# A change to a kernel

A Trainium2 kernel in raw Bass. Each change is traced through the code before it is run; then its result is given, and at the end why.

## The inputs

From the reference program:

~~~python
D_MODEL = 1024
BATCH = 1
SEQ = 256
DEPTH = 2
GRID_W = 64
CTX_LEN = 256
EPS = 1e-6
ROPE_THETA = 10000.0
Q_BLOCK = 128
D_MIX = D_MODEL
DA_HEADS = 4
DA_QK = 32
DA_V = 2 * DA_QK
DA_WIDTH = DA_HEADS * DA_V
DA_IN = 2 * DA_HEADS * 2 * DA_QK + DA_HEADS * DA_V
SSD_HEADS = 8
SSD_P = 64
SSD_INNER = SSD_HEADS * SSD_P
SSD_GROUPS = 2
SSD_STATE = 64
SSD_CONV = 3
SSD_CHUNK = 128
SSD_CONV_DIM = SSD_INNER + 2 * SSD_GROUPS * SSD_STATE
SSD_IN = SSD_INNER + SSD_CONV_DIM + 2 * SSD_HEADS
MLA_HEADS = 4
MLA_Q_RANK = 256
MLA_KV_RANK = 128
MLA_NOPE = 64
MLA_ROPE = 32
MLA_V = 64
MLA_WIDTH = MLA_HEADS * MLA_V
MLA_IN = MLA_Q_RANK + MLA_KV_RANK + MLA_ROPE
MLA_SCALE = (MLA_NOPE + MLA_ROPE) ** -0.5
IN_WIDTH = DA_IN + SSD_IN + MLA_IN
N_EXPERTS = 16
N_GROUPS = 4
TOP_K = 2
D_EXPERT = 512
kernel_name = 'hybrid_dit_diffattn_ssd_mla_moe'
~~~

The reference program's inputs, by name, type and shape:

~~~text
x: float32 [1, 256, 1024]
c: float32 [1, 1024]
ctx: float32 [1, 256, 1024]
c_ctx: float32 [1024]
norm_mix_g: float32 [2, 1024]
norm_ffn_g: float32 [2, 1024]
w_mod: float32 [2, 1024, 6144]
b_mod: float32 [2, 6144]
w_in: float32 [2, 1024, 2480]
w_out: float32 [2, 1024, 1024]
da_lambda: float32 [2, 4, 32]
da_subln_g: float32 [2, 64]
ssd_conv_w: float32 [2, 3, 768]
ssd_conv_b: float32 [2, 768]
ssd_dt_bias: float32 [2, 2, 8]
ssd_a_log: float32 [2, 2, 8]
ssd_d: float32 [2, 8]
ssd_norm_g: float32 [2, 512]
mla_q_norm_g: float32 [2, 256]
mla_kv_norm_g: float32 [2, 128]
mla_w_uq: float32 [2, 256, 384]
mla_w_ukv: float32 [2, 128, 512]
router_w: float32 [1024, 16]
router_bias: float32 [16]
exp_w_gate: float32 [2, 16, 1024, 512]
exp_w_up: float32 [2, 16, 1024, 512]
exp_w_down: float32 [2, 16, 512, 1024]
final_norm_g: float32 [1024]
~~~

## The kernel

This version passes the check below. Parts that the changes do not touch are left out, as marked.

~~~python
import math
from contextlib import ExitStack
import numpy as np
import concourse.bass as bass
from concourse import mybir
ALU = mybir.AluOpType
ACT = mybir.ActivationFunctionType
F32 = mybir.dt.float32
I32 = mybir.dt.int32
BF16 = mybir.dt.bfloat16
PARTS = 3
AX = mybir.AxisListType
P = 128
DM = 1024
KT = DM // P
NCTX, NLAT = 256, 256
T = NCTX + NLAT
TT = T // P
DEPTH = 2
GRID_W = 64
EPS = 1e-6
DA_H, DA_QK, DA_V = 4, 32, 64
SSD_H, SSD_P, SSD_N, SSD_INNER = 8, 64, 64, 512
QR, KVR = 256, 128
NOPE, ROPE = 64, 32
HD = NOPE + ROPE
IN_W = 2480
COL_QK, COL_V, COL_Z, COL_X, COL_BC, COL_DT = 0, 512, 768, 1280, 1792, 2048
NE, NG, DE = 16, 4, 512
DA_SCALE = DA_QK ** -0.5
MLA_SCALE = HD ** -0.5
V_BMOD, V_GMIX, V_GFFN, V_CONVW, V_CONVB, V_QG, V_KVG, V_SSDG, V_SUBG, V_FING, V_CCTX, V_C, NVEC = (
    0, 48, 56, 64, 82, 88, 90, 91, 95, 96, 104, 112, 120)
NVECS = (NVEC, V_FING)
V_GATE_MIX, V_GATE_FFN = 16, 40
B_DTB, B_ALOG, B_D, B_LAM, B_RB, NB = 0, 16, 32, 40, 168, 184
C_ID, C_MF, C_MB, C_ROT, C_COS, C_SIN, C_MROT, C_MCOS, C_MSIN, C_PE, C_PG, C_IOTA, C_TOK, NCONST = (
    0, 128, 256, 384, 512, 768, 1024, 1152, 1408, 1664, 1680, 1684, 1812, 1816)
RING = 4
SLOT = 4096
PER_EXPERT = 3
GROUP = 4
GATHERS = 4
MOD_BANK = 7
DEPTH_GROUPS = 3
MOD_PARTS = [(l, g, kk) for l in range(DEPTH) for g in range(DEPTH_GROUPS) for kk in range(5)]
LAG_OUT, LAG_NORM, LAG_TURN, LAG_PLACE = 7, 8, 9, 10
STEPS = NE // GROUP - 1
NOWHERE = 4096
def shape_constants():
# ... lines 51 to 61 left out
    rows = NLAT // GRID_W
    row = np.repeat(np.arange(rows), GRID_W).astype(np.float32)
    col = np.tile(np.arange(GRID_W), rows).astype(np.float32)
    nf = DA_QK // 4
    inv = np.float32(10000.0) ** (-np.arange(nf, dtype=np.float32) / np.float32(nf))
    ang = np.concatenate([row[:, None] * inv, col[:, None] * inv], axis=-1)
    cos, sin = np.cos(ang).T, np.sin(ang).T
    for m in range(P):
# ... lines 70 to 80 left out
def lam_init(layer):
    return 0.8 - 0.6 * math.exp(-0.3 * layer)
def attention_units(layer):
    return [(kind, t, hh, NCTX if P * t < NCTX else T)
            for t in range(0 if layer == 0 else NCTX // P, TT) for kind in ("da", "ml") for hh in range(DA_H)]
def state_steps(layer):
    return [(0, 0, 1), (1, 1, 0), (0, 1, 2), (1, 0, 3), (0, 2, 3), (1, 3, 2)]
def chunk_place(kind, n):
    if kind == 2:
        return PER_EXPERT * n + 4 if n < NE - 1 else PER_EXPERT * NE - 1
    return kind if n == 0 else PER_EXPERT * n - 1 + kind
CHUNK_AT = {chunk_place(kind, n): (kind, n) for kind in range(3) for n in range(NE)}
def head_part(s, lag):
    g, rest = divmod(s - lag, DA_H)
    return g if rest == 0 and g >= 0 else None
def z_after(layer, n):
    tiles = {1: 0, 3: 1, 5: 2} if layer == 0 else {1: 2, 3: 3}
    return tiles.get(n)
class Tally:
    def __init__(self, sem):
        self.sem, self.n = sem, 0
    def by(self, instruction):
        instruction.then_inc(self.sem, 1)
        self.n += 1
        return self.n
def hybrid_dit_kernel(nc, consts, x, c, ctx, c_ctx, norm_mix_g, norm_ffn_g, w_mod, b_mod, w_in, w_out, da_lambda,
                      da_subln_g, ssd_conv_w, ssd_conv_b, ssd_dt_bias, ssd_a_log, ssd_d, ssd_norm_g, mla_q_norm_g,
                      mla_kv_norm_g, mla_w_uq, mla_w_ukv, router_w, router_bias, exp_w_gate, exp_w_up, exp_w_down,
                      final_norm_g, out):
    with ExitStack() as stack:
        def sb(name, *shape, dtype=F32):
            return stack.enter_context(nc.sbuf_tensor(name, list(shape), dtype))
        sems = {}
        def S(name, layer=None):
            key = name if layer is None else f"{name}_{layer}"
            if key not in sems:
                sems[key] = stack.enter_context(nc.semaphore(key))
            return sems[key]
        FIRST_T = [0, 2]
# ... lines 120 to 132 left out
        gain = sb("gain", P, DEPTH, 2, KT, 2)
        wuq = sb("wuq", P, 2, DA_H * HD)
        wukv = sb("wukv", P, 512)
        rw = sb("rw", P, KT, NE)
        rstd = sb("rstd", P, T)
        small = sb("small", P, 64)
# ... lines 139 to 149 left out
        def take(n, where=None):
            a = at[0] if where is None else where
            if where is None:
                at[0] += n
            return arena[:, a:a + n]
# ... lines 155 to 194 left out
        hid_t = take(DE, moe_at + 9 * DM).rearrange("p (f s) -> p f s", s=P)
        counts_at = moe_at + 7 * DM + 512 + 192
        tri_bf, ones_bf = (take(P // 2, counts_at + 64 * i).bitcast(BF16) for i in range(2))
        chosen_bf = take(TT * NE // 2, counts_at + 128).bitcast(BF16).rearrange("p (t e) -> p t e", e=NE)
        u_tok = y_tok2
        vecrows = take(DEPTH * P, moe_at).rearrange("p (l n) -> p l n", l=DEPTH)
        tok = y_tok
        squares = take(KT * T, 0).rearrange("p (k t) -> p k t", t=T)
        u_rows = [nc.dram_tensor(f"u_rows{l}", (T - P * FIRST_T[l], DM), F32, kind="Internal").ap() for l in range(DEPTH)]
        y_rows = [nc.dram_tensor(f"y_rows{l}", (2 * T, DM), F32, kind="Internal").ap() for l in range(DEPTH)]
        ps = stack.enter_context(nc.psum_tensor("ps", [P, 8, 512], F32))
        chunks = []
        for g in range(3):
            chunks += [("mod", 0, g, k) for k in range(4)]
            if g == 0:
                chunks += [("in", 0, n, 0) for n in ("x", "bcv", "dtm", "qk", "z")]
        chunks += [("mod", 1, g, k) for g in range(3) for k in range(4)]
        chunks += [("out", 0, n, 0) for n in range(2)]
        moe_base = [len(chunks)]
        after = [("in", 1, n, 0) for n in ("x", "bcv", "dtm", "qk", "z")] + [("out", 1, n, 0) for n in range(2)]
        second = len(chunks) + NE * PER_EXPERT
        moe_base.append(second + len(after))
        ring_at = {k: i for i, k in enumerate(chunks)}
        ring_at.update({k: second + i for i, k in enumerate(after)})
        landed = [[S(f"ring_landed{s}", l) for s in range(RING)] for l in range(DEPTH)]
        def landed_sem(i):
            return landed[int(i >= second)][i % RING]
        pairs = [i for k, i in ring_at.items() if k[2] == "bcv"]
        def landed_count(i):
            start = second if i >= second else 0
            return 16 * sum(2 if j in pairs else 1 for j in range(start, i + 1) if j % RING == i % RING)
        IN_COLS = {"x": (COL_X, 512), "qk": (COL_QK, 512), "z": (COL_Z, 512), "dtm": (COL_DT, 432)}
        def first_column(layer, name, m):
            return P * FIRST_T[layer] if (name, m) in (("xbc", 5), ("lat", 0), ("lat", 1)) else 0
        def squares_of(name):
            return squares if name.endswith("ffn") else u
        NORMS = ["0mix", "0ffn", "1mix", "1ffn", "final"]
        eights = {n: 8 * i for i, n in enumerate(NORMS)}
        squares_base = dict(zip(NORMS, (0, 8, 16, 16 + TT - FIRST_T[0], 24 + TT - FIRST_T[0])))
        ready_base = dict(zip(NORMS, (0, 16, 32, 48, 56)))
        units0 = len(attention_units(0))
        def ut_count(layer, t, half):
            return 2 * (TT * layer + t - FIRST_T[layer]) + half
        entry = {}
        released = {}
        filled, evacuated = S("bank_filled"), S("bank_evacuated")
        vec_loads, bcast_loads = [], []
        for row, n, src in ((V_BMOD, 48, b_mod), (V_GMIX, 8, norm_mix_g), (V_GFFN, 8, norm_ffn_g),
                            (V_CONVW, 18, ssd_conv_w.rearrange("l a n -> l (a n)")), (V_CONVB, 6, ssd_conv_b),
                            (V_QG, 2, mla_q_norm_g), (V_KVG, 1, mla_kv_norm_g), (V_SSDG, 4, ssd_norm_g)):
            vec_loads.append((vecrows[row:row + n, :, :], src.rearrange("l (r p) -> r l p", p=P)))
        for a in range(2):
            vec_loads.append((vecrows[V_SUBG:V_SUBG + 1, :, 64 * a:64 * a + 64],
                              da_subln_g.rearrange("l (r p) -> r l p", r=1)))
        for row, src in ((V_FING, final_norm_g), (V_CCTX, c_ctx), (V_C, c[0])):
            vec_loads.append((vecrows[row:row + 8, 0, :], src.rearrange("(r p) -> r p", p=P)))
        for l in range(DEPTH):
            for at_b, n, src in ((B_DTB, 16, ssd_dt_bias[l].rearrange("a n -> (a n)")),
                                 (B_ALOG, 16, ssd_a_log[l].rearrange("a n -> (a n)")),
                                 (B_D, 8, ssd_d[l]), (B_LAM, 128, da_lambda[l].rearrange("a n -> (a n)")),
                                 (B_RB, 16, router_bias)):
                bcast_loads.append((bcast[:, l, at_b:at_b + n], src.partition_broadcast(P)))
        n_vec_dmas, n_bcast_dmas = len(vec_loads), len(bcast_loads) + 1
        block = stack.enter_context(nc.Block())
        def alone(engine):
            engine.sem_inc(S("carriers"), 1)
        @block.tensor
        def _(pe):
            def wait_chunk(key):
                i = ring_at[key]
                pe.wait_ge(landed_sem(i), landed_count(i))
                return ring[:, i % RING, :]
            def open_bank(name):
                i = len(entry)
                entry[name] = i
                if i >= 2:
                    pe.wait_ge(evacuated, i - 1)
                return ps[:, i % 2, :]
            def close_bank(last):
                last.then_inc(filled, 1)
            def read_back(name):
                pe.wait_ge(evacuated, entry[name] + 1)
            def tr(dst, src):
                n = src.shape[0]
                return nc.tensor.transpose(dst, src, ident[0:n, 0:n])
            def modulation(part):
                l, g, kk = part
                group = DEPTH_GROUPS * l + g
                bank = ps[:, MOD_BANK, :]
                if kk == 4:
                    pe.wait_ge(S("modrow_ready"), group + 1)
                    for s in range(4):
                        last = tr(bank[:, P * s:P * s + P], modrow[:, P * s:P * s + P])
                    last.then_inc(S("mod_turned"), 1)
                    return
                if kk == 0 and group:
                    pe.wait_ge(S("mod_placed"), group)
                w = wait_chunk(("mod", l, g, kk)).rearrange("p (k n) -> p k n", k=2)
                for k2 in range(2):
                    k = 2 * kk + k2
                    for j in range(4):
                        last = nc.tensor.matmul(bank[32 * j:32 * j + 32, :], cond[:, k, :],
                                                w[:, k2, 512 * j:512 * j + 512], start=(k == 0), stop=(k == 7),
# ... lines 298 to 300 left out
            def spare(n):
                for k in range(mod_done[0], min(mod_done[0] + n, len(MOD_PARTS))):
                    modulation(MOD_PARTS[k])
                mod_done[0] += n
            mod_done = [0]
            def mean_square(name, ready, src, n, c0):
                bank = open_bank(name)
                for k in range(n):
                    pe.wait_ge(ready[0], ready[1] + k + 1)
                    last = nc.tensor.matmul(bank[:, 0:T - c0], ones_mean[:, :], src[:, k, c0:T], start=(k == 0),
                                            stop=(k == n - 1))
                close_bank(last)
            def norm_mean(name, c0):
                pe.wait_ge(S("squares_summed"), NORMS.index(name) + 1)
                bank = open_bank(f"ms{name}")
                close_bank(nc.tensor.matmul(bank[:, 0:T - c0], ones_mean[:, :], rstd[:, c0:T], start=True, stop=True))
            def feature_major(name, w, n, c0, ready=None, width=P, row=0):
                bank = open_bank(name)
                for k in range(KT):
                    if ready is not None:
                        pe.wait_ge(S("u_ready"), ready + 2 * (k + 1))
                    last = nc.tensor.matmul(bank[row:row + width, 0:T - c0], w[:, k, n:n + width], u[:, k, c0:T],
                                            start=(k == 0), stop=(k == KT - 1))
                close_bank(last)
# ... lines 325 to 331 left out
            def in_chunk(l, n):
                width = 432 if n == "dtm" else 512
                w = wait_chunk(("in", l, n, 0))
                return w[:, 0:KT * width].rearrange("p (k n) -> p k n", n=width)
            def free_chunk(key, name):
                released[ring_at[key]] = (filled, entry[name] + 1)
            def project(l):
                first = FIRST_T[l]
                w = in_chunk(l, "x")
                for m in range(4):
                    feature_major(f"xbc{l}{m}", w, P * m, 0, ready_base[f"{l}mix"] if m == 0 else None)
                free_chunk(("in", l, "x", 0), f"xbc{l}3")
                w = in_chunk(l, "bcv")
                for m in range(2):
                    feature_major(f"xbc{l}{4 + m}", w, P * m, first_column(l, "xbc", 4 + m))
                for i in range(2):
                    token_major(f"v{l}{i}", w, 256, 256, [2 * i, 2 * i + 1])
                free_chunk(("in", l, "bcv", 0), f"v{l}1")
                w = in_chunk(l, "dtm")
                for m in range(3):
                    feature_major(f"lat{l}{m}", w, 16 + P * m, first_column(l, "lat", m))
                bank = open_bank(f"kr{l}")
                for k in range(KT):
                    for col, row in ((0, 0), (16 + QR + KVR, NOPE)):
                        last = nc.tensor.matmul(bank[row:row + ROPE, :], w[:, k, col:col + ROPE], u[:, k, :],
                                                start=(k == 0), stop=(k == KT - 1), tile_position=(0, row))
                close_bank(last)
                free_chunk(("in", l, "dtm", 0), f"kr{l}")
            def turn_steps(l):
                read_back(f"kr{l}")
                bank = open_bank(f"dt{l}")
                for t in range(TT):
                    last = tr(bank[:, 16 * t:16 * t + 16], rstd[0:16, P * t:P * t + P])
                close_bank(last)
            def project_qk(l, m):
                feature_major(f"qk{l}{m}", in_chunk(l, "qk"), P * m, 0 if m >= 2 or l == 0 else NCTX)
                if m == 3:
                    free_chunk(("in", l, "qk", 0), f"qk{l}3")
            def project_z(l, t):
                token_major(f"z{l}{t}", in_chunk(l, "z"), 0, 512, [t])
                if t == TT - 1:
                    free_chunk(("in", l, "z", 0), f"z{l}{TT - 1}")
            def latents_mean(l):
                c0 = P * FIRST_T[l]
                mean_square(f"cqms{l}", (S("latent_sq"), 3 * l), latent_sq, 2, c0)
                mean_square(f"ckvms{l}", (S("latent_sq"), 3 * l + 2), latent_sq[:, 2:3, :], 1, 0)
            def latents_up(l):
                c0 = P * FIRST_T[l]
                pe.wait_ge(S("wu_landed"), 32 * (l + 1))
                pe.wait_ge(S("latent_normed"), 3 * l + 3)
                for hh in range(DA_H):
                    bank = open_bank(f"qm{l}{hh}")
                    for m in range(2):
                        last = nc.tensor.matmul(bank[0:HD, 0:T - c0], wuq[:, m, HD * hh:HD * hh + HD],
                                                latent[:, m, c0:T], start=(m == 0), stop=(m == 1))
                    close_bank(last)
                for hh in range(DA_H):
                    bank = open_bank(f"km{l}{hh}")
                    close_bank(nc.tensor.matmul(bank[0:NOPE, :], wukv[:, P * hh:P * hh + NOPE], latent[:, 2, :],
                                                start=True, stop=True))
                wv = wukv[:, :].rearrange("p (h n) -> p h n", n=P)[:, :, NOPE:P]
                for i in range(2):
                    bank = open_bank(f"vm{l}{i}")
                    for j in range(2):
                        t = 2 * i + j
                        last = nc.tensor.matmul(bank[:, 256 * j:256 * j + 256].rearrange("p (h n) -> p h n", h=4),
                                                latent[:, 2, P * t:P * t + P], wv,
                                                start=True, stop=True)
                    close_bank(last)
            def rotate(l):
                for m in range(4):
                    if m == 2 and l == 0:
                        project_z(l, TT - 1)
                    read_back(f"qk{l}{m}")
                    bank = open_bank(f"qkrot{l}{m}")
                    close_bank(nc.tensor.matmul(bank[:, 0:NLAT], cst[:, C_ROT:C_ROT + P], qk[:, m, NCTX:T],
                                                start=True, stop=True))
                for hh in range(DA_H):
                    read_back(f"qm{l}{hh}")
                    bank = open_bank(f"qmrot{l}{hh}")
                    close_bank(nc.tensor.matmul(bank[0:HD, 0:NLAT], cst[0:HD, C_MROT:C_MROT + HD],
                                                qm[0:HD, hh, NCTX:T], start=True, stop=True))
                    spare(1)
                read_back(f"kr{l}")
                bank = open_bank(f"krrot{l}")
                close_bank(nc.tensor.matmul(bank[NOPE:HD, 0:NLAT],
                                            cst[NOPE:HD, C_ROT + NOPE:C_ROT + HD], km[NOPE:HD, 0, NCTX:T],
                                            start=True, stop=True))
                spare(1)
            def scan_start(l):
                pe.wait_ge(S("xbc_ready"), 6 * l + 6)
                for t in range(TT):
                    bank = open_bank(f"xs{l}{t}")
                    for m in range(4):
                        last = tr(bank[:, P * m:P * m + P], xbc[:, m, P * t:P * t + P])
                    close_bank(last)
# ... lines 428 to 486 left out
            def y_transposes(l, t, count):
                pe.wait_ge(S("y_normed", l), count)
                bank = open_bank(f"yT{l}{t}")
                for m in range(4):
                    last = tr(bank[:, P * m:P * m + P], y_acc[:, P * m:P * m + P])
                close_bank(last)
# ... lines 493 to 563 left out
            def router(l):
                c0 = P * FIRST_T[l]
                bank = open_bank(f"logits_t{l}")
                for k in range(KT):
                    pe.wait_ge(S("u_ready"), ready_base[f"{l}ffn"] + (2 if l == 0 else 1) * (k + 1))
                    last = nc.tensor.matmul(bank[0:NE, 0:T - c0], rw[:, k, :], u[:, k, c0:T], start=(k == 0),
                                            stop=(k == KT - 1))
                close_bank(last)
# ... lines 572 to 650 left out
                    def turn_hidden(q, n):
                        pe.wait_ge(S("hid_ready", l), p * NE + q * GROUP + (n + 1))
                        for f in range(4):
                            last = tr(ps[:, 5, P * f:P * f + P], hid[:, P * f:P * f + P])
                        last.then_inc(S("hid_turned", l), 1)
# ... lines 656 to 677 left out
            def add_experts(l):
                for i, t in enumerate(range(FIRST_T[l], TT)):
                    pe.wait_ge(S("y_combined", l), i + 1)
                    for half in range(2):
                        bank = open_bank(f"y{l}{t}{half}")
                        for m in range(4):
                            k = 4 * half + m
                            last = tr(bank[:, P * m:P * m + P], y_tok[:, t, P * k:P * k + P])
                        close_bank(last)
            pe.wait_ge(S("const_landed"), 16 * (1 + n_vec_dmas))
            pe.wait_ge(S("ones_ready"), 2)
            bank = open_bank("vecs")
            for l in range(DEPTH):
                last = tr(bank[:, P * l:P * l + NVECS[l]], vecrows[0:NVECS[l], l, :])
            close_bank(last)
            for t in range(TT):
# ... lines 694 to 737 left out
        def _(dve):
            step = Tally(S("vector_step"))
            read = Tally(evacuated)
            def link(ins):
                dve.wait_ge(step.sem, step.by(ins))
            def claim(name):
                assert read.n == entry[name], (name, read.n, entry[name])
                dve.wait_ge(filled, read.n + 1)
                return ps[:, read.n % 2, :]
            def emptied(ins):
                read.by(ins)
            def own_read():
                dve.wait_ge(read.sem, read.n)
# ... lines 751 to 772 left out
            def spare(n):
                for k in range(mod_done[0], min(mod_done[0] + n, len(MOD_PARTS))):
                    modulation(MOD_PARTS[k])
                mod_done[0] += n
# ... lines 777 to 787 left out
            def norm(name, c0):
                bank = claim(f"ms{name}")
                emptied(ts(rstd[:, c0:T], bank[:, 0:T - c0], EPS, None, ALU.add))
                if name == "0mix":
                    spare(5)
                dve.wait_ge(S("rstd_ready"), NORMS.index(name) + 1)
                for k in range(KT):
                    tt(u[:, k, c0:T], h[:, k, c0:T], rstd[:, c0:T], ALU.mult).then_inc(S("u_scaled"), 1)
# ... lines 796 to 814 left out
            def take_steps(l):
                bank = claim(f"dt{l}")[:, 0:64].rearrange("p (t d h) -> p d t h", t=TT, d=2)
                emptied(tt(sc[:, 0, :].rearrange("p (d t h) -> p d t h", d=2, t=TT), bank,
                           bcast[:, l, B_DTB:B_DTB + 16].rearrange("p (d h) -> p d h", d=2).unsqueeze(2)
                           .to_broadcast([P, 2, TT, SSD_H]), ALU.add))
            def take_qk(l, m):
                c0 = 0 if m >= 2 or l == 0 else NCTX
                emptied(v.tensor_copy(qk[:, m, c0:T], claim(f"qk{l}{m}")[:, 0:T - c0]))
            def take_z(l, t):
                emptied(v.tensor_copy(z[:, t, :], claim(f"z{l}{t}")))
            def latents_mean(l):
                c0 = P * FIRST_T[l]
                bank = claim(f"cqms{l}")
                emptied(ts(r_lat[:, 0, c0:T], bank[:, 0:T - c0], DM / QR, EPS, ALU.mult, ALU.add))
                bank = claim(f"ckvms{l}")
                emptied(ts(r_lat[:, 1, :], bank, DM / KVR, EPS, ALU.mult, ALU.add))
# ... lines 831 to 838 left out
            def latents_up(l):
                c0 = P * FIRST_T[l]
                for hh in range(DA_H):
                    emptied(v.tensor_copy(qm[0:HD, hh, c0:T], claim(f"qm{l}{hh}")[0:HD, 0:T - c0]))
                for hh in range(DA_H):
                    emptied(v.tensor_copy(km[0:NOPE, hh, :], claim(f"km{l}{hh}")[0:NOPE, :]))
                for i in range(2):
                    emptied(v.tensor_copy(v_ml[:, 2 * i:2 * i + 2, :],
                                          claim(f"vm{l}{i}").rearrange("p (t n) -> p t n", n=256)))
            def rope(dst, bank, cos, sin, r):
                emptied(tt(rope_tmp[r, :], bank[r, 0:NLAT], sin[r, :], ALU.mult))
                link(tt(dst, dst, cos[r, :], ALU.mult))
                own_read()
                link(tt(dst, dst, rope_tmp[r, :], ALU.add))
            def rotate(l):
                cos, sin = cst[:, C_COS:C_COS + NLAT], cst[:, C_SIN:C_SIN + NLAT]
# ... lines 855 to 866 left out
            def steps_start(l):
                stt(sc[:, 1, :], sc[:, 0, :], -1.0, sc[:, 0, :], ALU.mult, ALU.max).then_inc(S("dt_abs"), 1)
            def steps_one(l):
                dve.wait_ge(S("dt_exp"), 2 * l + 1)
                ts(sc[:, 3, :], sc[:, 2, :], 1.0, None, ALU.add).then_inc(S("dt_u"), 1)
# ... lines 872 to 918 left out
            def scan_tiles(l):
                first = FIRST_T[l]
                for i, t in enumerate(range(first, TT)):
# ... lines 922 to 942 left out
                    dve.wait_ge(S("y_summed", l), i + 1)
                    for d, dst in ((1, y_two), (0, y_acc)):
                        last = tt(dst.rearrange("p (g h n) -> p g h n", g=2, h=4),
                                  ps[:, 5:7, 256 * d:256 * d + 256].rearrange("p g (h n) -> p g h n", h=4),
                                  sc[:, 3, 32 * d + 8 * t:32 * d + 8 * t + 8].rearrange("p (g h) -> p g h", g=2)
# ... lines 948 to 957 left out
            def y_norm(l, t):
                i = t - FIRST_T[l]
                dve.wait_ge(S("y_gated", l), i + 1)
                dve.wait_ge(S("y_squared", l), i + 1)
                ts(y_acc, y_acc, small[:, 0:1], None, ALU.mult).then_inc(S("y_normed", l), 1)
            def y_turned(l, t):
                bank = claim(f"yT{l}{t}")
                for m in range(4):
                    last = ts(u[:, 2 + m, P * t:P * t + P], bank[:, P * m:P * m + P],
                              vec[:, l, V_SSDG + m:V_SSDG + m + 1], None, ALU.mult)
                emptied(last)
# ... lines 969 to 1072 left out
                def g4(ap):
                    return ap.rearrange("p t (g e) -> p t g e", g=NG)
# ... lines 1075 to 1141 left out
            def experts(l):
                tiles = range(FIRST_T[l], TT)
                nt = len(tiles)
                iota = cst[:, C_IOTA:C_IOTA + P]
                dve.wait_ge(S("passes_ready"), l + 1)
                dve.sem_inc(S("y_scaled", l), 1)
                n_more = v.value_load(passes[0:1, l:l + 1], min_val=0, max_val=TT - 1)
                with dve.Fori(0, n_more + 1) as p:
                    dve.wait_ge(S("scatters_ended", l), p * (NE + 1) + 1)
                    alone(dve)
                    with dve.Fori(0, NE // GROUP) as q:
                        for j in range(GROUP):
                            for i, t in enumerate(tiles):
                                ts(onehot[:, j * nt + i, :], iota, pos[:, t, bass.ds(q * GROUP + j, 1)], None,
                                   ALU.is_equal).then_inc(S("onehot_ready", l), 1)
                        dve.wait_ge(S("lists_summed", l), p * (NE // GROUP) + q + 1)
                        sums = small[:, 48:48 + 3 * GROUP].rearrange("p (j c) -> p j c", c=3)
                        v.tensor_reduce(sums, ps[:, 4, 0:3 * PARTS * GROUP].rearrange(
                            "p (j s c) -> p j c s", s=PARTS, c=3), AX.X, ALU.add).then_inc(S("parts_summed", l), 1)
                        dve.wait_ge(S("parts_summed", l), p * (NE // GROUP) + q + 1)
                        here = bass.ds(q * GROUP, GROUP)
                        ts(row_in[:, here], sums[:, :, 0], float(NOWHERE), None, ALU.add)
                        ts(row_out[:, here], sums[:, :, 1], float(NOWHERE), None, ALU.add)
                        v.tensor_copy(gate_list[:, here], sums[:, :, 2]).then_inc(S("lists_ready", l), 1)
                    ts(pos[:, FIRST_T[l]:TT, :], pos[:, FIRST_T[l]:TT, :], -float(P), None,
                       ALU.add).then_inc(S("pos_moved", l), 1)
                    dve.wait_ge(S("pos_moved", l), p + 1)
                    def hidden(q, n):
                        dve.wait_ge(S("silu_done", l), p * NE + q * GROUP + (n + 1))
                        dve.wait_ge(S("up_done", l), p * NE + q * GROUP + (n + 1))
                        tt(hid, silu_g, ps[:, 2 * (n % 2) + 1, :], ALU.mult).then_inc(S("hid_ready", l), 1)
                    def scale(q, n):
                        dve.wait_ge(S("down_done", l), p * NE + q * GROUP + (n + 1))
                        dve.wait_ge(S("scatters_ended", l), p * (NE + 1) + q * GROUP + (n + 1))
                        ts(y_slots[:, n % 2, :].rearrange("p (b n) -> p b n", b=2), ps[:, 6:8, :],
                           gate_list[:, bass.ds(q * GROUP + n, 1)], None, ALU.mult).then_inc(S("y_scaled", l), 1)
                    hidden(0, 0)
                    with dve.Fori(0, STEPS) as q:
                        for n in range(GROUP):
                            hidden(q, n + 1)
                            scale(q, n)
                    for n in range(STEPS * GROUP, NE - 1):
                        hidden(0, n + 1)
                        scale(0, n)
                    scale(0, NE - 1)
# ... lines 1187 to 1197 left out
            link(v.reciprocal(small[:, 32:48], small[:, 32:48]))
            tt(cond[:, :, 0:2].rearrange("p k c -> p c k"), vec[:, 0, V_CCTX:V_CCTX + 16].rearrange(
                "p (c k) -> p c k", c=2), small[:, 32:48].rearrange("p (c k) -> p c k", c=2),
               ALU.mult).then_inc(S("cond_ready"), 1)
# ... lines 1202 to 1205 left out
            for k in range(KT):
                add_square("0mix", 0, k)
            dve.wait_ge(S("bcast_landed"), 16 * n_bcast_dmas)
            for l in range(DEPTH):
                norm(f"{l}mix", 0)
# ... lines 1211 to 1239 left out
        def _(act):
            a = nc.scalar.activation
            step = Tally(S("scalar_step"))
            def link(ins):
                act.wait_ge(step.sem, step.by(ins))
            def wait_evac(name):
                act.wait_ge(evacuated, entry[name] + 1)
            def rsqrt(dst, src, sem, scale=1.0, bias=0.0):
                link(a(dst, src, ACT.Ln, scale=scale, bias=bias))
                a(dst, dst, ACT.Exp, scale=-0.5).then_inc(sem, 1)
            def norm(name, c0, source, gains, shifts):
                if name in ("1mix", "final"):
                    for t in range(TT if name == "1mix" else NLAT // P):
                        t = t if name == "1mix" else NCTX // P + t
                        wait_evac(f"{source}{t}1")
                        cols = slice(P * t, P * t + P)
                        a(u[:, :, cols], h[:, :, cols], ACT.Square).then_inc(S("squares"), 1)
                for k in range(KT if name not in ("1mix", "final") else 0):
                    wait_evac("h31" if source is None else f"{source}{k}")
                    a(squares_of(name)[:, k, c0:T], h[:, k, c0:T], ACT.Square).then_inc(S("squares"), 1)
                wait_evac(f"ms{name}")
                rsqrt(rstd[:, c0:T], rstd[:, c0:T], S("rstd_ready"))
                if gains is not None:
                    act.wait_ge(S("gain_ready"), gains[0])
                for k in range(KT):
                    act.wait_ge(S("u_scaled"), eights[name] + k + 1)
                    if gains is None:
                        a(u[:, k, c0:T], u[:, k, c0:T], ACT.Identity,
                          scale=vec[:, 0, V_FING + k:V_FING + k + 1]).then_inc(S("u_ready"), 1)
                    else:
                        for s in range(c0 // NCTX, 2):
                            cols = u[:, k, NCTX * s:NCTX * s + NCTX]
                            a(cols, cols, ACT.Identity, scale=gains[1][:, k, s:s + 1],
                              bias=shifts[:, k, s:s + 1]).then_inc(S("u_ready"), 1)
# ... lines 1274 to 1288 left out
            def latents_mean(l):
                c0 = P * FIRST_T[l]
                wait_evac(f"cqms{l}")
                rsqrt(r_lat[:, 0, c0:T], r_lat[:, 0, c0:T], S("r_lat_ready"))
                wait_evac(f"ckvms{l}")
                rsqrt(r_lat[:, 1, :], r_lat[:, 1, :], S("r_lat_ready"))
            def steps(l):
                act.wait_ge(S("dt_abs"), l + 1)
                a(sc[:, 2, :], sc[:, 1, :], ACT.Exp, scale=-1.0).then_inc(S("dt_exp"), 1)
                link(a(sc[:, 7, 0:16], bcast[:, l, B_ALOG:B_ALOG + 16], ACT.Exp))
                act.wait_ge(S("dt_u"), l + 1)
                a(sc[:, 6, :], sc[:, 3, :], ACT.Ln).then_inc(S("dt_exp"), 1)
# ... lines 1301 to 1345 left out
            def experts(l):
                f = FIRST_T[l]
                wait_evac(f"logits{l}")
                lg, aff = rt[:, 0, f:TT, :], rt[:, 1, f:TT, :]
                a(aff, lg, ACT.Exp, scale=-1.0).then_inc(S("logits_exp"), 1)
                for t in range(f, TT):
                    for half in range(2):
                        act.wait_ge(S("ut_turned"), ut_count(l, t, half) + 1)
                        nc.scalar.copy(u_tok[:, t, 512 * half:512 * half + 512],
                                       ps[:, 2 + half, :]).then_inc(S("ut_taken"), 1)
                    if t == TT - 1:
                        break
                    act.wait_ge(S("ut_taken"), ut_count(l, t, 1) + 1)
                    act.dma_start(u_rows[l][P * (t - f):P * (t - f) + P, :], u_tok[:, t, :]).then_inc(
                        S("u_stored", l), 16)
                act.wait_ge(S("passes_ready"), l + 1)
                n_more = nc.scalar.value_load(passes[0:1, l:l + 1], min_val=0, max_val=TT - 1)
                with act.Fori(0, n_more + 1) as p:
                    def copy_x(q, n, half):
                        act.wait_ge(S("x_turned", l), p * (2 * NE) + q * (2 * GROUP) + (2 * n + half + 1))
                        nc.scalar.copy(x_t[:, n % 2, 4 * half:4 * half + 4, :],
                                       ps[:, 4, :].rearrange("p (k s) -> p k s", s=P)).then_inc(S("x_t_ready", l), 1)
                    def silu(q, n):
                        act.wait_ge(S("gate_done", l), p * NE + q * GROUP + (n + 1))
                        a(silu_g, ps[:, 2 * (n % 2), :], ACT.Silu).then_inc(S("silu_done", l), 1)
                    def copy_hidden(q, n):
                        act.wait_ge(S("hid_turned", l), p * NE + q * GROUP + (n + 1))
                        nc.scalar.copy(hid_t, ps[:, 5, :].rearrange("p (f s) -> p f s", s=P)).then_inc(
                            S("hid_t_ready", l), 1)
                    def step(q, n):
                        silu(q, n + 1)
                        if n + 2 < NE:
                            copy_x(q, n + 2, 0)
                            copy_x(q, n + 2, 1)
                        copy_hidden(q, n + 1)
                    copy_x(0, 0, 0)
                    copy_x(0, 0, 1)
                    silu(0, 0)
                    copy_x(0, 1, 0)
                    copy_x(0, 1, 1)
                    copy_hidden(0, 0)
                    with act.Fori(0, STEPS) as q:
                        for n in range(GROUP):
                            step(q, n)
                    for n in range(STEPS * GROUP, NE - 1):
                        step(0, n)
                act.wait_ge(S("all_scattered", l), 1)
                for t in range(f, TT):
                    for k, dst in enumerate((y_tok, y_tok2)):
                        act.dma_start(dst[:, t, :], y_rows[l][T * k + P * t:T * k + P * t + P, :]).then_inc(
                            S(f"y_back{t}", l), 16)
            act.dma_start(cst[:, :], consts).then_inc(S("const_landed"), 16)
            for dst, src in vec_loads:
                act.dma_start(dst, src).then_inc(S("const_landed"), 16)
            def load_up(l):
                act.dma_start(wuq[:, :, :], mla_w_uq[l].rearrange("(k p) n -> p k n", p=P)).then_inc(S("wu_landed"), 16)
                act.dma_start(wukv[:, :], mla_w_ukv[l]).then_inc(S("wu_landed"), 16)
            wait_evac("vecs")
            a(small[:, 32:48], vec[:, 0, V_CCTX:V_CCTX + 16], ACT.Exp, scale=-1.0).then_inc(S("cond_exp"), 1)
            for dst, src in bcast_loads:
                act.dma_start(dst, src).then_inc(S("bcast_landed"), 16)
            act.dma_start(rw[:, :, :], router_w.rearrange("(k p) e -> p k e", p=P)).then_inc(S("bcast_landed"), 16)
            load_up(0)
            gain_count = {(0, 0): 1, (0, 1): 2, (1, 0): 3, (1, 1): 4}
            for l in range(DEPTH):
                norm(f"{l}mix", 0, None if l == 0 else "y0", (gain_count[(l, 0)], gain[:, l, 0]), mod[:, l, 0:8, :])
                project(l)
                steps(l)
                latents_mean(l)
                scan(l)
                attention(l)
                if l == 0:
                    load_up(1)
                norm(f"{l}ffn", P * FIRST_T[l], f"mix{l}", (gain_count[(l, 1)], gain[:, l, 1]), mod[:, l, 24:32, :])
                experts(l)
            norm("final", NCTX, "y1", None, None)
        @block.gpsimd
        def _(pool):
            g = nc.gpsimd
            def hb(ap):
                return ap.unsqueeze(2).to_broadcast([P, SSD_H, SSD_P])
            def xs(t):
                return xbc[:, 0:4, P * t:P * t + P].rearrange("p m (a n) -> p m a n", a=2)
            def xb(ap):
                return ap.rearrange("p (m a) -> p m a", a=2).unsqueeze(3).to_broadcast([P, 4, 2, SSD_P])
            def experts(l):
                pool.sem_inc(S("scatters_ended", l), 1)
                pool.wait_ge(S("ut_taken"), ut_count(l, TT - 1, 1) + 1)
                g.dma_start(u_rows[l][P * (TT - 1 - FIRST_T[l]):P * (TT - FIRST_T[l]), :],
                            u_tok[:, TT - 1, :]).then_inc(S("scattered", l), 16)
                pool.wait_ge(S("passes_ready"), l + 1)
                n_more = g.value_load(passes[0:1, l:l + 1], min_val=0, max_val=TT - 1)
                pool.wait_ge(S("u_stored", l), 16 * (TT - FIRST_T[l] - 1))
                pool.wait_ge(S("scattered", l), 16)
                with pool.Fori(0, n_more + 1) as p:
                    def gather(q, n):
                        pool.wait_ge(S("lists_ready", l), p * (NE // GROUP) + q + (n // GROUP + 1))
                        if n >= GATHERS:
                            pool.wait_ge(S("x_turned", l), p * (2 * NE) + q * (2 * GROUP) + 2 * (n - GATHERS + 1))
                        alone(pool)
                        k = n % GROUP
                        g.tensor_copy(row_in_now[:, k:k + 1], row_in[:, bass.ds(q * GROUP + n, 1)]).then_inc(
                            S("row_in_copied", l), 1)
                        pool.wait_ge(S("row_in_copied", l), p * NE + q * GROUP + (n + 1))
                        alone(pool)
                        g.indirect_dma_start(x_slots[:, n % GATHERS, :], None, u_rows[l],
                                             bass.IndirectOffsetOnAxis(ap=row_in_now[:, k:k + 1], axis=0),
                                             bounds_check=P * (TT - FIRST_T[l]) - 1, oob_is_err=False).then_inc(
                            S(f"gathered{n % GATHERS}", l), 16)
                    def scatter(q, n):
                        pool.wait_ge(S("y_scaled", l), p * NE + q * GROUP + (n + 2))
                        alone(pool)
                        k = n % GROUP
                        g.tensor_copy(row_out_now[:, k:k + 1], row_out[:, bass.ds(q * GROUP + n, 1)]).then_inc(
                            S("row_out_copied", l), 1)
                        pool.wait_ge(S("row_out_copied", l), p * NE + q * GROUP + (n + 1))
                        pool.wait_ge(S("scattered", l), p * (16 * NE) + q * (16 * GROUP) + 16 * (n + 1))
                        pool.sem_inc(S("scatters_ended", l), 1)
                        g.indirect_dma_start(y_rows[l], bass.IndirectOffsetOnAxis(ap=row_out_now[:, k:k + 1], axis=0),
                                             y_slots[:, n % 2, :], None, bounds_check=2 * T - 1,
                                             oob_is_err=False).then_inc(S("scattered", l), 16)
                    for n in range(GATHERS):
                        gather(0, n)
                    with pool.Fori(0, STEPS) as q:
                        for n in range(GROUP):
                            gather(q, n + GATHERS)
                            scatter(q, n)
                    for n in range(STEPS * GROUP, NE):
                        if n + GATHERS < NE:
                            gather(0, n + GATHERS)
                        scatter(0, n)
                    pool.wait_ge(S("scattered", l), p * (16 * NE) + 16 * (NE + 1))
                    pool.sem_inc(S("scatters_ended", l), 1)
                pool.sem_inc(S("all_scattered", l), 1)
                for t in range(FIRST_T[l], TT):
                    pool.wait_ge(S(f"y_back{t}", l), 32)
                    g.tensor_tensor(y_tok[:, t, :], y_tok[:, t, :], y_tok2[:, t, :], ALU.add).then_inc(
                        S("y_combined", l), 1)
            for l in range(DEPTH):
                first = FIRST_T[l]
                pool.wait_ge(S("to_end_ready"), l + 1)
                for n, (d, t, _) in enumerate(state_steps(l)):
                    if n >= 2:
                        pool.wait_ge(filled, entry[f"state{l}{n - 2}"] + 1)
                    g.tensor_tensor(xdt[:, n % 2, :].rearrange("p (m a n) -> p m a n", m=4, a=2), xs(t),
                                    xb(sc[:, 5, 32 * d + 8 * t:32 * d + 8 * t + 8]), ALU.mult).then_inc(
                        S("xde_ready", l), 1)
                for i, t in enumerate(range(first, TT)):
                    for d in range(2):
                        if i:
                            pool.wait_ge(S("y_summed", l), i)
                        g.tensor_tensor(ew[:, d, :, :], tri[d].unsqueeze(1).to_broadcast([P, SSD_H, P]),
                                        sc[:, 2, 32 * d + 8 * t:32 * d + 8 * t + 8].unsqueeze(2).to_broadcast(
                                            [P, SSD_H, P]), ALU.mult).then_inc(S("rows_built", l), 1)
                    for d in range(2):
                        if i == 0:
                            pool.wait_ge(filled, entry[f"state{l}{len(state_steps(l)) - 1}"] + 1)
                        last = g.tensor_tensor(xdt[:, d, :].rearrange("p (m a n) -> p m a n", m=4, a=2), xs(t),
                                               xb(sc[:, 1, 32 * d + 8 * t:32 * d + 8 * t + 8]), ALU.mult)
                    if i:
                        pool.wait_ge(S("y_gated", l), i)
                    g.tensor_tensor(y_skip.rearrange("p (m a n) -> p m a n", m=4, a=2), xs(t),
                                    xb(bcast[:, l, B_D:B_D + 8]), ALU.mult).then_inc(S("skip_ready", l), 1)
                    pool.wait_ge(evacuated, entry[f"cb{l}{t}1"] + 1)
                    for d in range(2):
                        pool.wait_ge(S("decay_exp", l), 2 * i + d + 1)
                        for gg in range(2):
                            part = ew[:, d, 4 * gg:4 * gg + 4, :]
                            last = g.tensor_tensor(part, part, gm[:, d, gg, :].unsqueeze(1).to_broadcast([P, 4, P]),
                                                   ALU.mult)
                        last.then_inc(S("w_ready", l), 1)
                experts(l)
        @block.sync
        def _(sp):
            def chunk_source(key):
                kind, l, n, k = key
                if kind == "mod":
                    return [(2 * 2048, w_mod[l].rearrange("(k p) n -> p k n", p=P)[:, 2 * k:2 * k + 2,
                                                                                 2048 * n:2048 * n + 2048], 0, 2048)]
                w = w_in[l].rearrange("(k p) n -> p k n", p=P)
                if kind == "out":
                    return [(SLOT, w_out[l].rearrange("(k p) n -> p k n", p=P)[:, :, 512 * n:512 * n + 512], 0, 512)]
                if n == "bcv":
                    return [(SLOT, w[:, :, COL_BC:COL_BC + 256], 0, 512), (SLOT, w[:, :, COL_V:COL_V + 256], 256, 512)]
                col, width = IN_COLS[n]
                return [(KT * width, w[:, :, col:col + width], 0, width)]
            def load(i, key):
                if i >= RING:
                    sp.wait_ge(*released[i - RING])
                for total, src, a, row in chunk_source(key):
                    dst = ring[:, i % RING, 0:total].rearrange("p (k n) -> p k n", n=row)[:, :, a:a + src.shape[2]]
                    sp.dma_start(dst, src).then_inc(landed_sem(i), 16)
            def experts(l):
                base = moe_base[l]
                gate = exp_w_gate[l].rearrange("e (k p) n -> p e k n", p=P)
                up = exp_w_up[l].rearrange("e (k p) n -> p e k n", p=P)
                down = exp_w_down[l].rearrange("e (f p) n -> p e f n", p=P)
                readers = [S("gate_done", l), S("up_done", l), S("down_done", l)]
                per = GROUP * PER_EXPERT
                total = NE * PER_EXPERT
                def send(c, q):
                    kind, n = CHUNK_AT[c % total]
                    src, width = ((gate, DE), (up, DE), (down, DM))[kind]
                    slot = (base + c) % RING
                    sp.dma_start(ring[:, slot, :].rearrange("p (o k n) -> p o k n", o=1, n=width),
                                 src[:, bass.ds(q * GROUP + n, 1), :, :]).then_inc(landed[l][slot], 16)
                def wait_reader(c, p, q):
                    kind, n = CHUNK_AT[c - RING]
                    sp.wait_ge(readers[kind], p * NE + q * GROUP + (n + 1))
                for c in range(RING):
                    sp.wait_ge(*released[base + c - RING])
                    send(c, 0)
                def one_pass(p):
                    first = RING + 2
                    for c in range(RING, first):
                        wait_reader(c, p, 0)
                        send(c, 0)
                    with sp.Fori(0, STEPS) as q:
                        for c in range(first, first + per):
                            wait_reader(c, p, q)
                            send(c, q)
                    for c in range(first + STEPS * per, total):
                        wait_reader(c, p, 0)
                        send(c, 0)
                sp.wait_ge(S("passes_ready"), l + 1)
                n_more = nc.sync.value_load(passes[0:1, l:l + 1], min_val=0, max_val=TT - 1)
                with sp.If(n_more > 0):
                    with sp.Fori(0, n_more) as p:
                        one_pass(p)
                        for c in range(total, total + RING):
                            wait_reader(c, p, 0)
                            send(c, 0)
                one_pass(n_more)
                for c in range(total - RING, total):
                    kind, n = CHUNK_AT[c]
                    released[base + c] = (readers[kind], n_more * NE + (n + 1))
            for t in range(TT):
                tokens = (ctx if t < 2 else x).rearrange("b (t p) n -> p (b t) n", p=P)
                sp.dma_start(tok[:, t, :], tokens[:, t % 2, :]).then_inc(S("tokens_landed", t), 16)
            sp.wait_ge(S("const_landed"), 16 * (1 + n_vec_dmas))
            for i, key in enumerate(chunks):
                load(i, key)
            experts(0)
            for i, key in enumerate(after):
                load(second + i, key)
            experts(1)
            for t in (2, 3):
                for half in range(2):
                    sp.wait_ge(evacuated, entry[f"out{t}{half}"] + 1)
                    sp.dma_start(out.rearrange("b (t p) n -> p (b t) n", p=P)[:, t - 2, 512 * half:512 * half + 512],
                                 tok[:, t, 512 * half:512 * half + 512]).then_inc(S("out_stored"), 16)
            sp.wait_ge(S("out_stored"), 64)
_INS = ["x", "c", "ctx", "c_ctx", "norm_mix_g", "norm_ffn_g", "w_mod", "b_mod", "w_in", "w_out", "da_lambda",
        "da_subln_g", "ssd_conv_w", "ssd_conv_b", "ssd_dt_bias", "ssd_a_log", "ssd_d", "ssd_norm_g", "mla_q_norm_g",
        "mla_kv_norm_g", "mla_w_uq", "mla_w_ukv", "router_w", "router_bias", "exp_w_gate", "exp_w_up", "exp_w_down",
        "final_norm_g"]
def kernel(**inputs):
    import concourse.bacc as bacc
    from concourse.bass_utils import run_bass_kernel_spmd as run
    nc = bacc.Bacc("TRN2", target_bir_lowering=False, num_devices=1)
    arrays = {"in_constants": shape_constants()}
    args = [nc.dram_tensor("in_constants", (P, NCONST), F32, kind="ExternalInput").ap()]
    for name in _INS:
        a = np.ascontiguousarray(inputs[name])
        arrays[f"in_{name}"] = a
        args.append(nc.dram_tensor(f"in_{name}", a.shape, mybir.dt.from_np(a.dtype), kind="ExternalInput").ap())
    args.append(nc.dram_tensor("out_0", (1, NLAT, DM), F32, kind="ExternalOutput").ap())
    hybrid_dit_kernel(nc, *args)
    r = run(nc, [arrays], core_ids=[0])
    return r.results[0]["out_0"]
~~~

## The check

Each version is built for the chip and then run in the instruction-level simulator with its race detector on. The run must end, and the outputs must be finite and agree with the reference within bounds. A version can fail by a data race, a semaphore race, a deadlock, NaN or inf, wrong values, a read of memory that it has not written, or a refusal by the build. The simulator fills memory that was never written with NaN and refuses most reads of bytes that still belong to an earlier tile.

## Change 1, to the kernel above

~~~diff
--- before.py
+++ after.py
@@ -239,6 +239,8 @@
         released = {}
         filled, evacuated = S("bank_filled"), S("bank_evacuated")
         vec_loads, bcast_loads = [], []
+        for row, src in ((V_C, c[0]), (V_CCTX, c_ctx), (V_FING, final_norm_g)):
+            vec_loads.append((vecrows[row:row + 8, 0, :], src.rearrange("(r p) -> r p", p=P)))
         for row, n, src in ((V_BMOD, 48, b_mod), (V_GMIX, 8, norm_mix_g), (V_GFFN, 8, norm_ffn_g),
                             (V_CONVW, 18, ssd_conv_w.rearrange("l a n -> l (a n)")), (V_CONVB, 6, ssd_conv_b),
                             (V_QG, 2, mla_q_norm_g), (V_KVG, 1, mla_kv_norm_g), (V_SSDG, 4, ssd_norm_g)):
@@ -246,8 +248,6 @@
         for a in range(2):
             vec_loads.append((vecrows[V_SUBG:V_SUBG + 1, :, 64 * a:64 * a + 64],
                               da_subln_g.rearrange("l (r p) -> r l p", r=1)))
-        for row, src in ((V_FING, final_norm_g), (V_CCTX, c_ctx), (V_C, c[0])):
-            vec_loads.append((vecrows[row:row + 8, 0, :], src.rearrange("(r p) -> r p", p=P)))
         for l in range(DEPTH):
             for at_b, n, src in ((B_DTB, 16, ssd_dt_bias[l].rearrange("a n -> (a n)")),
                                  (B_ALOG, 16, ssd_a_log[l].rearrange("a n -> (a n)")),
@@ -377,7 +377,7 @@
                 mean_square(f"ckvms{l}", (S("latent_sq"), 3 * l + 2), latent_sq[:, 2:3, :], 1, 0)
             def latents_up(l):
                 c0 = P * FIRST_T[l]
-                pe.wait_ge(S("wu_landed"), 32 * (l + 1))
+                pe.wait_ge(S("wu_landed", l), 32)
                 pe.wait_ge(S("latent_normed"), 3 * l + 3)
                 for hh in range(DA_H):
                     bank = open_bank(f"qm{l}{hh}")
@@ -1398,14 +1398,10 @@
             for dst, src in vec_loads:
                 act.dma_start(dst, src).then_inc(S("const_landed"), 16)
             def load_up(l):
-                act.dma_start(wuq[:, :, :], mla_w_uq[l].rearrange("(k p) n -> p k n", p=P)).then_inc(S("wu_landed"), 16)
-                act.dma_start(wukv[:, :], mla_w_ukv[l]).then_inc(S("wu_landed"), 16)
+                act.dma_start(wuq[:, :, :], mla_w_uq[l].rearrange("(k p) n -> p k n", p=P)).then_inc(S("wu_landed", l), 16)
+                act.dma_start(wukv[:, :], mla_w_ukv[l]).then_inc(S("wu_landed", l), 16)
             wait_evac("vecs")
             a(small[:, 32:48], vec[:, 0, V_CCTX:V_CCTX + 16], ACT.Exp, scale=-1.0).then_inc(S("cond_exp"), 1)
-            for dst, src in bcast_loads:
-                act.dma_start(dst, src).then_inc(S("bcast_landed"), 16)
-            act.dma_start(rw[:, :, :], router_w.rearrange("(k p) e -> p k e", p=P)).then_inc(S("bcast_landed"), 16)
-            load_up(0)
             gain_count = {(0, 0): 1, (0, 1): 2, (1, 0): 3, (1, 1): 4}
             for l in range(DEPTH):
                 norm(f"{l}mix", 0, None if l == 0 else "y0", (gain_count[(l, 0)], gain[:, l, 0]), mod[:, l, 0:8, :])
@@ -1481,6 +1477,11 @@
                     pool.wait_ge(S(f"y_back{t}", l), 32)
                     g.tensor_tensor(y_tok[:, t, :], y_tok[:, t, :], y_tok2[:, t, :], ALU.add).then_inc(
                         S("y_combined", l), 1)
+            for dst, src in bcast_loads:
+                g.dma_start(dst, src).then_inc(S("bcast_landed"), 16)
+            g.dma_start(wuq[:, :, :], mla_w_uq[0].rearrange("(k p) n -> p k n", p=P)).then_inc(S("wu_landed", 0), 16)
+            g.dma_start(wukv[:, :], mla_w_ukv[0]).then_inc(S("wu_landed", 0), 16)
+            g.dma_start(rw[:, :, :], router_w.rearrange("(k p) e -> p k e", p=P)).then_inc(S("bcast_landed"), 16)
             for l in range(DEPTH):
                 first = FIRST_T[l]
                 pool.wait_ge(S("to_end_ready"), l + 1)
@@ -1582,7 +1583,6 @@
             for t in range(TT):
                 tokens = (ctx if t < 2 else x).rearrange("b (t p) n -> p (b t) n", p=P)
                 sp.dma_start(tok[:, t, :], tokens[:, t % 2, :]).then_inc(S("tokens_landed", t), 16)
-            sp.wait_ge(S("const_landed"), 16 * (1 + n_vec_dmas))
             for i, key in enumerate(chunks):
                 load(i, key)
             experts(0)
~~~

### Trace

1. The diff, in its order.
- `vec_loads`: the three single-layer rows (V_C, V_CCTX, V_FING) move to the front. Touches `vecrows` and `const_landed`.
- PE `latents_up`: `wait_ge(S("wu_landed"), 32 * (l + 1))` becomes `wait_ge(S("wu_landed", l), 32)`.
- Activation `load_up`: increments go to `S("wu_landed", l)`.
- Activation loses the ten `bcast_loads`, the `rw` load and `load_up(0)`.
- Pool gains the ten loads, `wuq`, `wukv` and `rw`, at its head.
- SP loses `sp.wait_ge(S("const_landed"), 16 * (1 + n_vec_dmas))` before the chunk loads.

2. `vec_loads` order. Entries: 8 from the first table, 2 for V_SUBG, 3 single-layer, so 13 before and after. Rows written in layer 0: V_C 112..119, V_CCTX 104..111 and V_FING 96..103 would need V_FING = 96, and the tuple has to settle this. The names are V_BMOD 0, V_GMIX 48, V_GFFN 56, V_CONVW 64, V_CONVB 82, V_QG 88, V_KVG 90, V_SSDG 91, V_SUBG 95, V_FING 96, V_CCTX 104, V_C 112, NVEC 120. So NVECS = (120, 96), and the three blocks are rows 96..119 of layer 0. V_SUBG is row 95 only. Every destination is disjoint, so order cannot change a byte. The PE waits for 16 * 14 = 224 on `const_landed`, which 1 + 13 DMAs give exactly. No intermediate value is awaited in the printed lines.

3. Does the `dst` shape survive the move? `vecrows[row:row + 8, 0, :]` is [8, 128] and the source `(r p) -> r p` is [8, 128]. The append line is identical text, and `vecrows` is defined above both positions. Legal.

4. `wu_landed`. Does each key receive 32 before its wait? Layer 0: Pool issues `wuq` and `wukv`, 16 each, into `wu_landed_0`. Layer 1: `load_up(1)` on Activation, `if l == 0: load_up(1)`, 16 each into `wu_landed_1`. The PE waits for 32 on each. The full sum is awaited with nothing else adding to it, so neither wait can be met by a different DMA's increments. The old name has no printed user left: its waiter and both incrementers were renamed. One semaphore more is used (two keys for one); the total cannot be formed from the printed lines.

5. Overwriting `wuq`/`wukv` for layer 1. Two queues now write the same tensor: Pool for layer 0, Activation for layer 1. Can the second land before the first? The PE reads `wuq` only after `wu_landed_0` reaches 32, and Activation's `load_up(1)` follows `attention(0)` in its stream. Attention uses the projections made by `latents_up(0)`, and Activation afterwards is ordered by waits such as `wait_evac`; the body of `attention` is left out. The PE is in order and DVE empties `km0..`, `vm0..` after `filled`. Any wait in attention on a later bank implies these matmuls ended, and those imply that both Pool DMAs landed. The write-after-read edge is the old one, and the write-after-write edge follows through it.

6. `bcast_landed`. `n_bcast_dmas = len(bcast_loads) + 1` = 11. Pool gives ten plus `rw` = 11, so 176. DVE waits `16 * n_bcast_dmas` = 176 before `norm("0mix")`. The two `wu` loads sit between them in Pool's stream but use another semaphore. All 11 needed, all 11 issued, all from one engine. Since the wait is for the total, out-of-order landing does no harm.

7. Readers of `bcast` other than DVE. Activation: `a(sc[:, 7, 0:16], bcast[...])` follows `wait_ge(S("dt_abs"), l + 1)`, incremented by DVE in `steps_start`, after DVE's 176 wait. Pool: `xb(bcast[:, l, B_D:B_D + 8])` comes after `to_end_ready`; the increment is in a left-out part. Pool also waits there on `filled` for `state{l}5` and on `evacuated` for `cb..`, which DVE reaches only after its 176 wait. `rw`: the PE's `router` waits for `u_ready` at layer 0 ffn, produced by Activation after `u_scaled` by DVE. Covered.

8. The removed `wait_evac("vecs")` ahead of those loads. It used to hold `bcast`, `rw`, `wuq` and `wukv` writes until the vector rows had been evacuated. Does one of these destinations share bytes with `vecrows`, `tok` or `squares`? `rw`, `wuq`, `wukv` are own `sb` tensors. The declaration of `bcast` is left out. Its layer 1 columns are loaded once and read in layer 1. In between, layer 0's MoE writes `y_tok` (which is `tok`), its `latents_up` writes `qm` (over the bytes of `vecrows`), and `squares` at 0 is written by norm 0ffn. A `bcast` sharing bytes with any of these would already have lost layer 1's data. No conflict follows.

9. Are these transfers legal from Pool? None casts: `F32` tensors against sources taken as F32. None transposes. Destinations are SBUF with partitions in dim 0. `rw` and `wuq` step dim 0 by partition, and the rest is inside a row. The Trainium skill's DMA page lets gpsimd issue plain loads, and a broadcast source may repeat. Descriptors: `bcast` about 10 * 128, `wuq` 256, `wukv` 128, `rw` 1024 runs of 64 bytes, about 2700 pairs. The hang page warns of too many for the 16 KiB per partition carveout; with 16 partitions and 16-byte descriptors the 16 engines' rings together hold about 16384, so it fits.

10. Can Pool stall at its head? The 13 loads have no wait before them; the next line is the old `to_end_ready` wait. DVE needs `bcast_landed`, which now depends on nothing. No cycle.

11. SP without the `const_landed` wait. Chunks 0..3 now go to `ring` slots 0..3 right after the tokens; chunk 4 waits on `released[0]`. Could early ring writes hit `vecrows`, `cst` or `tok` while these land? The PE reads `vecrows` only after `const_landed` too, so the old SP wait and the PE's transposes were already unordered; a shared byte would have raced there. `cst` is read all through the kernel while the ring turns over. `tok` is likewise read by the PE's first transposes beside ring loads. So the ring is disjoint from all three.

12. Did that wait order anything later on SP? Ring readers outside `experts` use `wait_chunk` with `landed_count(i)`, and there a slot's second load waits on `*released[i - RING]`; `experts` has its own `wait_slot` and `wait_reader`. The output stores wait on `evacuated`. `value_load` follows `passes_ready`. Nothing leaned on `const_landed`.

13. Weighing. No fault was found. The riskiest new access is Pool's write of `wuq`/`wukv` beside Activation's later write of the same bytes; `pe.wait_ge(S("wu_landed", l), 32)` closes it with the bank waits behind it. The next is the early `bcast` write, closed by DVE's 176 wait. The forecast is a pass, with some doubt left by undisplayed declarations.

Verdict before the run: it passes the check (chance of passing: 91 in 100).

### Result

The version passed the check. It also gave the right result on a Trainium2 chip.

## Why change 1 passed

A near version deadlocked:

~~~text
DeadlockException: Deadlock detected!
simulate(): machine quiescent with 41 timeline(s) still parked — deadlock:
  core 0 I-374: parked on SemWait { wait: SyncWait { sync_type: semaphore, id: 125, ant_name: Some("wu_landed_0"), wait_mode: sem_ge_imm, wait_value: Some(32), wait_reg: None }, receive_overhead_ns: 12 }
  core 0 I-3751: parked on SemWait { wait: SyncWait { sync_type: semaphore, id: 108, ant_name: Some("bank_filled"), wait_mode: sem_ge_imm, wait_value: Some(36), wait_reg: None }, receive_overhead_ns: 7 }
[cut]
~~~

From that version to this one:

~~~diff
--- before.py
+++ after.py
@@ -1481,5 +1481,5 @@
                 g.dma_start(dst, src).then_inc(S("bcast_landed"), 16)
             g.dma_start(wuq[:, :, :], mla_w_uq[0].rearrange("(k p) n -> p k n", p=P)).then_inc(S("wu_landed", 0), 16)
-            g.dma_start(wukv[:, :], mla_w_ukv[0]).then_inc(S("wu_landed"), 16)
+            g.dma_start(wukv[:, :], mla_w_ukv[0]).then_inc(S("wu_landed", 0), 16)
             g.dma_start(rw[:, :, :], router_w.rearrange("(k p) e -> p k e", p=P)).then_inc(S("bcast_landed"), 16)
             for l in range(DEPTH):
~~~

The place that could most easily have broken is the split of `wu_landed` into one semaphore per layer while the two layer 0 loads move to Pool. In `S(name, layer=None)` the key is `name` when no layer is given and `f"{name}_{layer}"` otherwise, so `S("wu_landed")` and `S("wu_landed", 0)` are two semaphores. In the passing version Pool's `wuq` load and `wukv` load each add 16 to `wu_landed_0`, and the tensor engine's `pe.wait_ge(S("wu_landed", l), 32)` is met. Layer 1 gets its 32 from `load_up(1)`.

In the near version the `wukv` load increments `S("wu_landed")`, which no printed line waits on. `wu_landed_0` stops at 16. The message shows I-374 parked on `wu_landed_0` for 32, which is the wait in `latents_up(0)`. I-3751, parked on `bank_filled` for 36, is likely a reader of a bank that the stopped tensor engine never fills.

The deciding rule comes from the code: each wait's key must receive its whole count. The DMA page adds that only the full count means all data landed. Moving the loads to Pool also holds: all 11 loads still reach the 176 that the vector engine awaits, and none of the 13 has a wait before it.

The trace in hindsight. The forecast was right. Step 4 decided it: it matched both increments of 16 to each layer's key and noted that the old name has no user left. Step 8 is false in "The removed `wait_evac("vecs")`": that line stays on Activation, and the loads moved out from behind it. Step 7 is false where it lets the wait on `evacuated` for `cb..` cover Pool's read of `bcast`: for the first tile the `B_D` read stands before that wait. Steps 5, 7, 8 and 11 lean partly on left-out lines: `attention`, the `to_end_ready` increment and the declarations of `bcast` and `ring`. The pass leaves no race found there in the simulator, and the chip run gave the right result.

To carry over. When one semaphore is split into per-layer ones and some of its loads move to another engine, list every increment under its exact key and check that each key's sum reaches the value its wait names.
